# A change to a kernel

A Trainium2 kernel in raw Bass. Each change is traced through the code before it is run; then its result is given, and at the end why.

## The inputs

From the reference program:

~~~python
D_MODEL = 1024
BATCH = 1
SEQ = 512
DEPTH = 1
DEC_BATCH = 8
DEC_SEQ = 1
PAST_LEN = 2048
PAGE_SIZE = 128
HEAD_DIM = 64
N_HEADS = D_MODEL // HEAD_DIM
N_KV = 4
HPG = N_HEADS // N_KV
CMP_STRIDE = 16
CMP_BLOCK = 2 * CMP_STRIDE
CMP_HIDDEN = HEAD_DIM
SEL_BLOCK = 64
N_SELECT = 16
WINDOW = 512
Q_BLOCK = 128
S5_WIDTH = D_MODEL // 2
S5_CH = 16
S5_GROUPS = S5_WIDTH // S5_CH
S5_STATE = 64
D_FF = 4 * D_MODEL
D_Q = N_HEADS * HEAD_DIM
D_KV = N_KV * HEAD_DIM
D_IN = D_Q + 6 * D_KV + 3 * N_HEADS + S5_WIDTH + 2 * D_MODEL
SPLITS = [D_Q, D_Q + 6 * D_KV, D_Q + 6 * D_KV + 3 * N_HEADS, D_Q + 6 * D_KV + 3 * N_HEADS + S5_WIDTH]
EPS = 1e-6
NEG = -1e30
FORCE = 1e4
WIN_CACHE = min(WINDOW, PAST_LEN)
N_PAGES = PAST_LEN // PAGE_SIZE
N_PHYS = DEC_BATCH * N_PAGES + max(1, (DEC_BATCH * N_PAGES) // 4)
kernel_name = 'nsa_s5_gated_hybrid_step'
~~~

The reference program's inputs, by name, type and shape:

~~~text
x_prompt: float32 [1, 512, 1024]
x_sample: float32 [8, 1, 1024]
cache_kv_cmp: float32 [160, 128, 2, 4, 64]
cache_kv_slc: float32 [160, 128, 2, 4, 64]
state_kv_win: float32 [8, 512, 2, 4, 64]
state_s5: float32 [8, 32, 64, 2]
page_table: int32 [8, 16]
norm_mix_pre: float32 [1024]
norm_mix_post: float32 [1024]
norm_mlp_pre: float32 [1024]
norm_mlp_post: float32 [1024]
w_in: float32 [1024, 5168]
cmp_pe_k: float32 [32, 64]
cmp_w1_k: float32 [32, 64, 64]
cmp_w2_k: float32 [64, 64]
cmp_pe_v: float32 [32, 64]
cmp_w1_v: float32 [32, 64, 64]
cmp_w2_v: float32 [64, 64]
s5_a_re: float32 [32, 64]
s5_a_im: float32 [32, 64]
s5_log_dt: float32 [32]
s5_b_re: float32 [32, 64, 16]
s5_b_im: float32 [32, 64, 16]
s5_c_re: float32 [32, 16, 64]
s5_c_im: float32 [32, 16, 64]
s5_d: float32 [512]
s5_w_glu: float32 [512, 512]
s5_b_glu: float32 [512]
w_branch_nsa: float32 [1024, 1024]
w_branch_s5: float32 [512, 1024]
w_out: float32 [1024, 1024]
w_mlp_up: float32 [1024, 4096]
w_mlp_down: float32 [4096, 1024]
~~~

## The kernel

This version passes the check below. Parts that the changes do not touch are left out, as marked.

~~~python
from contextlib import ExitStack
import numpy as np
import concourse.bass as bass
from concourse import mybir
ALU = mybir.AluOpType
ACT = mybir.ActivationFunctionType
AX = mybir.AxisListType.X
F32 = mybir.dt.float32
BF16 = mybir.dt.bfloat16
I32 = mybir.dt.int32
P = 128
D = 1024
KD = D // P
T = 512
TT = T // P
NB = 8
NT = T + NB
HALF = NT // 2
PAGE = 128
N_PAGES = 16
N_PHYS = 160
NG, HPG, DH = 4, 4, 64
NH = NG * HPG
KVW = 2 * NG * DH
STRIDE = 16
NCH = N_PAGES * PAGE // STRIDE
NC = NCH - 1
NCP = T // STRIDE - 1
SELB = 64
NSEL = 33
TOPK = 16
WIN = 512
G5, N5, C5 = 32, 64, 16
NST = G5 // 2
FF = 4096
KF = FF // P
EPS = 1e-6
NEG = -1e30
FORCE = 1e4
C_KV = 1024
C_GN = C_KV + 3 * KVW
C_U = C_GN + 3 * NH
C_GM = C_U + 512
TWO_PI = 2.0 * np.pi
RND = 12582912.0
SLOT = 4096
NS = 3
CO_ID = 0
CO_MASK = CO_ID + P
CO_CMASK = CO_MASK + P
CO_ROWV = CO_CMASK + TT * NCP
CO_HSUM = CO_ROWV + TT
CO_HSUMT = CO_HSUM + 32
CO_BM = CO_HSUMT + P
CO_BMT = CO_BM + NB
CO_HM = CO_BMT + P
CO_ROW = CO_HM + NH
CO_N = CO_ROW + 2
def shape_constants():
    c = np.zeros((P, CO_N), np.float32)
    i = np.arange(P)
    c[:, CO_ID:CO_ID + P] = np.eye(P)
    c[:, CO_MASK:CO_MASK + P] = np.where(i[None, :] > i[:, None], NEG, 0)
    for t in range(TT):
        q = i + P * t
        ok = (16 * np.arange(NCP) + 31)[None, :] <= q[:, None]
        c[:, CO_CMASK + NCP * t:CO_CMASK + NCP * (t + 1)] = np.where(ok, 0, NEG)
        c[:, CO_ROWV + t] = q >= 31
    c[:, CO_HSUM:CO_HSUM + 32] = i[:, None] // HPG == np.arange(32)[None, :]
    c[:32, CO_HSUMT:CO_HSUMT + P] = i[None, :] // HPG == np.arange(32)[:, None]
    c[:, CO_BM:CO_BM + NB] = i[:, None] // NH == np.arange(NB)[None, :]
    c[:NB, CO_BMT:CO_BMT + P] = i[None, :] // NH == np.arange(NB)[:, None]
    c[:, CO_HM:CO_HM + NH] = i[:, None] % NH == np.arange(NH)[None, :]
    c[:, CO_ROW], c[:, CO_ROW + 1] = 2 * i, 2 * (i % 8)
    j = np.arange(NSEL)
    tie = np.broadcast_to((j[None, :] < j[:, None]).astype(np.float32), (32, NSEL, NSEL)).copy()
    return c, tie
def stream_plan():
    plan = [("win", (C_U, 512), 1)]
    plan += [("win", (C_KV + KVW * c, 512), 1) for c in range(3)]
    plan += [("win", (C_GN, 3 * NH), 1)]
    plan += [("q", (p,), 8) for p in range(2)]
    for b in range(NB):
        for half in range(2):
            plan.append(("cmp", (b, half), 1))
    plan += [("cmp", (NB, half), 1) for half in range(2)]
    for q in range(5):
        plan += [("page", (0, q, bh), 16 if q < 4 else 4) for bh in range(2)]
    for q in range(5):
        plan += [("page", (1, q, bh), 16 if q < 4 else 4) for bh in range(2)]
    plan += [("glu", (), 1)]
    plan += [("mix", (m,), 7) for m in range(KD)]
    plan += [("out", (m,), 1) for m in range(2)]
    plan += [("up", (m,), 1) for m in range(KF // 4)]
    plan += [("down", (m,), 1) for m in range(KD)]
    return plan
PLAN = stream_plan()
SLAB = {(k, a): n for n, (k, a, _) in enumerate(PLAN)}
GATHERED = [n for n, (k, a, _) in enumerate(PLAN) if (k == "cmp" and a[0] < NB) or (k == "page" and a[1] < 4)]
def landed_counts():
    counts, total = [], {}
    for n, (_, _, dmas) in enumerate(PLAN):
        key = (n % NS, n in GATHERED)
        total[key] = total.get(key, 0) + 16 * dmas
        counts.append(total[key])
    return counts
LANDED = landed_counts()
def projection_units():
    units = [("gemm", ("win", (C_U, 512)), m, P, ("u", m)) for m in range(4)]
    units += [("bb", ri, q) for ri in range(2) for q in range(4)]
    units += [("cc", ri, q) for ri in range(2) for q in range(4)]
    units += [("h0",), ("bus",)]
    rest = []
    prev = None
    for c in range(3):
        for m in range(4):
            rest.append(("gemm", ("win", (C_KV + KVW * c, 512)), m, P, ("kv", c, m)))
            if prev is not None:
                rest.append(("tr", *prev))
            prev = (c, m)
    rest.append(("tr", *prev))
    rest.append(("gemm", ("win", (C_GN, 3 * NH)), 0, 3 * NH, ("gn",)))
    rest.append(("gemm", ("q", (0,)), 0, P, ("q", 0)))
    rest.append(("trg",))
    rest += [("gemm", ("q", (i // 4,)), i % 4, P, ("q", i)) for i in range(1, 8)]
    return units, rest
HEAD_UNITS, REST_UNITS = projection_units()
N_UNITS_A = len(HEAD_UNITS) + len(REST_UNITS)
KV_TILES = [(c, m) for c in range(3) for m in range(4)]
def build(nc, a):
    with ExitStack() as ctx:
        def sb(name, shape, dt=F32):
            return ctx.enter_context(nc.sbuf_tensor(name, shape, dt))
        def sem(name):
            return ctx.enter_context(nc.semaphore(name))
        consts = sb("consts", [P, CO_N])
        idb = sb("idb", [P, P], BF16)
        maskb = sb("maskb", [P, P], BF16)
        pages = sb("pages", [P, NB * N_PAGES], I32)
        pages8 = sb("pages8", [P, NB], I32)
        row_kv = sb("row_kv", [P, 2, NB * N_PAGES], I32)
        row_cmp = sb("row_cmp", [P, 2, NB], I32)
        hT = sb("hT", [P, KD, NT])
        QO = sb("QO", [P, 2 * KD * NT])
        KVU = sb("KVU", [P, 12 * NT])
        kvs = sb("kvs", [NB, 3 * KVW])
        R = sb("R", [P, 16896])
        stream = sb("stream", [P, NS, SLOT])
        small = sb("small", [P, 1600])
        qT = QO[:, 0:KD * NT].rearrange("p (k t) -> p k t", t=NT)
        oT = QO[:, KD * NT:].rearrange("p (k t) -> p k t", t=NT)
        kT = KVU[:, 0:4 * NT].rearrange("p (k t) -> p k t", t=NT)
# ... lines 153 to 156 left out
        def tiny(n):
            used[0] += n
            assert used[0] <= 1600
            return small[:, used[0] - n:used[0]]
# ... lines 161 to 179 left out
        cmx, csm = tiny(NH), tiny(NH)
        PS = ctx.enter_context(nc.psum_tensor("PS", [P, 8, 512], F32))
        consts_in = sem("consts_in")
        x_in = sem("x_in")
        pages_in = sem("pages_in")
# ... lines 185 to 187 left out
        slab_in = [sem(f"slab_in{i}") for i in range(NS)]
        rows_in = [sem(f"rows_in{i}") for i in range(NS)]
        slab_used = sem("slab_used")
        act_ch = sem("act_ch")
        dve_ch = sem("dve_ch")
# ... lines 193 to 244 left out
        od_full = sem("od_full")
# ... lines 246 to 248 left out
        cs_done = sem("cs_done")
# ... lines 250 to 267 left out
        od_ready = sem("od_ready")
        s5_store = sem("s5_store")
        BBT = R[:, 0:4096].rearrange("p (r i c) -> p r i c", r=2, i=NST)
        CCT = R[:, 4096:8192].rearrange("p (r i c) -> p r i c", r=2, i=NST)
        BBP = R[:, 8192:12288].rearrange("p (r i c) -> p r i c", r=2, i=NST)
        CCP = R[:, 12288:16384].rearrange("p (r i c) -> p r i c", r=2, i=NST)
        TAB = R[:, 8192:16384].rearrange("p (s r i t) -> p s r i t", s=2, r=2, i=4)
        WK = R[:, 16384:16896]
        STO = R[0:9, 8192:12288].rearrange("p (i c r) -> p i c r", i=NST, r=2)
# ... lines 277 to 286 left out
        XT = R[:, 0:1536].rearrange("p (s c) -> p s c", s=3)
        w1c = R[:, 1536:3584].rearrange("p (k s h) -> p k s h", k=2, s=8)
        SH = R[:, 3584:4096]
        PRE = R[:, 4096:4608]
        GEL = R[:, 4608:5120]
        w2 = R[:, 5120:5184]
        peT = R[:, 5184:5216].rearrange("p (k s) -> p k s", k=2)
        kcT = R[:, 5216:7520].rearrange("p (b q n) -> p b q n", b=9, q=2)
        vc = R[:, 7520:9824].rearrange("p (b c) -> p b c", b=9)
        ROWSP = R[:, 9824:9824 + 6144].rearrange("p (w g s d) -> p w g s d", w=3, g=4, s=8)
        QP = R[:, 9824:11872].rearrange("p (q b c) -> p q b c", q=2, b=NB)
        SA = R[:, 11872:13921]
        SW = R[:, 13921:14434]
        SC = R[:, 14434:14563]
        IMP = R[0:32, 14564:14697]
        SSEL = R[0:32, 14700:14733]
        SELX = R[:, 14740:14773]
        GH = R[:, 14780:14828]
        CMPA = R[0:32, 14828:15917].rearrange("p (j i) -> p j i", j=NSEL)
        CMPB = R[0:32, 1536:2625].rearrange("p (j i) -> p j i", j=NSEL)
        TIE = R[0:32, 15917 - 0:15917 + 0]
        TIE = R[0:32, 2625:3714].rearrange("p (j i) -> p j i", j=NSEL)
        PTA = R[:, 1536:4096].rearrange("p (g c) -> p g c", c=P)
        PTN = R[0:NB, 4096:4352].rearrange("p (r c) -> p r c", r=2)
        PTC = R[:, 4352:4480]
        PNB = R[:, 4480:4496].rearrange("p (r b) -> p r b", r=2)
        PP = R[:, 9824:11872].rearrange("p (s r c) -> p s r c", s=2, r=2)
        PTP = R[:, 11872:13920].rearrange("p (s g c) -> p s g c", s=2, g=8)
        PTPC = R[:, 13920:14176].rearrange("p (s c) -> p s c", s=2)
        PCP = R[:, 14176:14176 + TT * NH * NCP].rearrange("p (t h n) -> p t h n", t=TT, h=NH)
# ... lines 317 to 325 left out
        fT = R[:, 0:KF * NT].rearrange("p (k t) -> p k t", t=NT)
        def slab(n):
            return stream[:, n % NS, :]
        def wait_slab(eng, n):
            eng.wait_ge((rows_in if n in GATHERED else slab_in)[n % NS], LANDED[n])
        def pair(u):
            return PS[:, 2 * (u % 2):2 * (u % 2) + 2, :]
        def halves(ap):
            return ap.rearrange("p (h t) -> p h t", h=2)
        UA = N_UNITS_A
        U_GLU = UA
        U_MIX = U_GLU + 4
        U_OUT = U_MIX + 4 * KD
        U_UP = U_OUT + 2 * KD
        U_DOWN = U_UP + KF
        RS = [(b, half, kind, s4) for b in range(NB + 1) for half in range(2) for kind in range(2) for s4 in range(4)]
        KR = [(q, b, p) for q in range(5) for b in range(NB) for p in range(2)]
        N_RS = len(RS)
        TASKS = [(t, p, h, j) for t in range(TT) for p in range(2) for h in range(HPG) for j in range(2)]
        NTK = len(TASKS)
        OUT_ORDER = [("g", 0)]
# ... lines 347 to 351 left out
        def _(sp):
            sp.dma_start(consts[:, :], a["consts"]).then_inc(consts_in, 16)
            sp.dma_start(xtm[:, 0:TT, :], a["x_prompt"].rearrange("o (t p) d -> p (o t) d", p=P)).then_inc(x_in, 16)
            sp.dma_start(xtm[0:NB, TT, :], a["x_sample"].rearrange("b o d -> (b o) d")).then_inc(x_in, 16)
            wq = a["w_in"].rearrange("(k p) c -> p k c", p=P)
            for n, (kind, arg, count) in enumerate(PLAN):
                if n in GATHERED:
                    continue
                if n >= NS:
                    sp.wait_ge(slab_used, n - NS + 1)
                S = slab(n)
                done = slab_in[n % NS]
                if kind == "win":
                    c0, w = arg
                    sp.dma_start(S[:, 0:KD * w].rearrange("p (k c) -> p k c", c=w),
                                 wq[:, :, c0:c0 + w]).then_inc(done, 16)
                elif kind == "q":
                    dst = S.rearrange("p (k h j d) -> p k h j d", k=KD, h=HPG, j=2)
                    for j in range(2):
                        for h in range(HPG):
                            c0 = ((2 * arg[0] + j) * HPG + h) * DH
                            sp.dma_start(dst[:, :, h, j, :], wq[:, :, c0:c0 + DH]).then_inc(done, 16)
                elif kind == "cmp":
                    for s_ in kv_store:
                        sp.wait_ge(s_, 16 * len(KV_TILES) // 4)
                    sp.dma_start(S[0:NCP + 1, :], a["kv_cmp_prompt"].rearrange(
                        "o (n f s) k g d -> f (o n) (s k g d)", f=2, s=8)[arg[1]]).then_inc(done, 16)
                elif kind == "page":
                    kv, q, bh = arg
                    dst = S.rearrange("p (b g c) -> p b g c", b=4, g=4)
                    for b4 in range(4):
                        src = a["state_kv_win"][4 * bh + b4].rearrange("(g t) k x d -> t k g (x d)", t=P)[:, kv]
                        sp.dma_start(dst[:, b4], src).then_inc(done, 16)
                elif kind == "glu":
                    sp.dma_start(S[:, 0:2048].rearrange("p (k c) -> p k c", k=4),
                                 a["s5_w_glu"].rearrange("(k p) c -> p k c", p=P)).then_inc(done, 16)
                elif kind == "mix":
                    c0 = arg[0] * P
                    dst = S[:, 0:3 * D].rearrange("p (w k c) -> p w k c", w=3, c=P)
                    for w in range(2):
                        sp.dma_start(dst[:, w], wq[:, :, C_GM + w * D + c0:C_GM + w * D + c0 + P]).then_inc(done, 16)
                    wn = a["w_branch_nsa"].rearrange("(q j h d) c -> q j d h c", q=2, j=2, h=HPG)
                    for q in range(2):
                        for j in range(2):
                            sp.dma_start(dst[64 * j:64 * j + 64, 2, 4 * q:4 * q + 4, :],
                                         wn[q, j][:, :, c0:c0 + P]).then_inc(done, 16)
                    sp.dma_start(S[:, 3 * D:3 * D + 512].rearrange("p (k c) -> p k c", c=P),
                                 a["w_branch_s5"].rearrange("(k p) c -> p k c", p=P)[:, :, c0:c0 + P]
                                 ).then_inc(done, 16)
                elif kind == "out":
                    sp.dma_start(S.rearrange("p (k c) -> p k c", c=512),
                                 a["w_out"].rearrange("(k p) c -> p k c", p=P)[:, :, 512 * arg[0]:512 * arg[0] + 512]
                                 ).then_inc(done, 16)
                elif kind == "up":
                    sp.dma_start(S.rearrange("p (k c) -> p k c", c=512),
# ... lines 407 to 412 left out
        ROWS = [P] * TT + [NB]
        N_PAR = 14
        NORM_UNITS = [(t, half) for t in range(5) for half in range(2)]
        @block.gpsimd
        def _(pool):
            n_ch = [0]
            def link(ins):
                n_ch[0] += 1
                ins.then_inc(pool_ch, 1)
                pool.wait_ge(pool_ch, n_ch[0])
# ... lines 423 to 428 left out
            for grp in range(4):
# ... lines 430 to 438 left out
                while m < T:
# ... lines 440 to 452 left out
                    if m < T:
# ... lines 454 to 457 left out
                        link(nc.gpsimd.tensor_tensor(ui[:, c], tp1[:, c], tp1[:, c], ALU.add))
                nc.gpsimd.tensor_copy(tp0[:, 0:1], ur[:, 0:1]).then_inc(table_ready, 1)
            pool.wait_ge(rows_ready, 1)
            cmp_rows = a["cache_kv_cmp"].rearrange("n (c s) k g d -> (n c) (s k g d)", s=8)
            slc_rows = a["cache_kv_slc"].rearrange("n t k g d -> (n t k) (g d)")
            for n in GATHERED:
                kind, arg, _ = PLAN[n]
                pool.wait_ge(slab_used, n - NS + 1)
                if kind == "cmp":
                    b, half = arg
                    pool.indirect_dma_start(slab(n), None, cmp_rows, bass.IndirectOffsetOnAxis(
                        ap=row_cmp[:, half, b:b + 1], axis=0)).then_inc(rows_in[n % NS], 16)
                    continue
                kv, q, bh = arg
                dst = slab(n).rearrange("p (b g c) -> p b g c", b=4, g=4)
                for b4 in range(4):
                    for g in range(4):
                        at = (4 * bh + b4) * N_PAGES + 4 * q + g
                        pool.indirect_dma_start(dst[:, b4, g, :], None, slc_rows, bass.IndirectOffsetOnAxis(
                            ap=row_kv[:, kv, at:at + 1], axis=0)).then_inc(rows_in[n % NS], 16)
            for n, (t, p, h, j) in enumerate(TASKS):
                head = (2 * p + j) * HPG + h
                pool.wait_ge(as_rec, n + 1)
                for r in range(2):
                    k = 2 * (n % 2) + r
# ... lines 483 to 485 left out
                ins.then_inc(as_p, 1)
            pool.wait_ge(copies, 16)
        @block.scalar
        def _(act):
            n_ch = [0]
            def link(ins):
                n_ch[0] += 1
                ins.then_inc(act_ch, 1)
                act.wait_ge(act_ch, n_ch[0])
            def par(dst, src):
                act.dma_start(dst, src, allow_slow_non_contiguous=True).then_inc(par_in, 16)
            act.dma_start(pages[:, :], a["page_table"].rearrange("b (o n) -> o (b n)", o=1).to_broadcast(
                [P, NB * N_PAGES])).then_inc(pages_in, 16)
# ... lines 499 to 516 left out
            def rms(src, junk_):
                for t, r in enumerate(ROWS):
                    link(nc.scalar.activation(junk_[0:r, :], src[0:r, t, :], ACT.Square,
                                              accum_out=ssq[0:r, t:t + 1]))
                nc.scalar.activation(ssq[:, 0:TT], ssq[:, 0:TT], ACT.Sqrt, scale=1.0 / D,
                                     bias=epsb[:, :])
                nc.scalar.activation(ssq[0:NB, TT:5], ssq[0:NB, TT:5], ACT.Sqrt, scale=1.0 / D,
                                     bias=epsb[0:NB, :]).then_inc(root_ready, 1)
# ... lines 525 to 624 left out
            def xt_evac(r, w):
                act.wait_ge(xt_full, r + 1)
                if r >= 3:
                    act.wait_ge(xt_used, r - 2)
                bank = 4 + r % 3 if r < N_RS else 6 + (r - N_RS) % 2
                nc.scalar.activation(XT[:, r % 3, 0:w], PS[:, bank, 0:w], ACT.Copy).then_inc(xt_ready, 1)
            def gelu(b):
                w = 4 * (NC if b < NB else NCP)
                act.wait_ge(pre_ready, b + 1)
                if b:
                    act.wait_ge(l2_full, b)
                nc.scalar.activation(GEL[:, 0:w], PRE[:, 0:w], ACT.Gelu_apprx_tanh).then_inc(gelu_ready, 1)
# ... lines 637 to 664 left out
            for t in range(TT):
# ... lines 666 to 744 left out
        def _(dve):
            n_ch = [0]
            def link(ins):
                n_ch[0] += 1
                ins.then_inc(dve_ch, 1)
                dve.wait_ge(dve_ch, n_ch[0])
            V = nc.vector
# ... lines 752 to 759 left out
                def evac(t):
                    for half in range(2):
                        v = first + 2 * t + half
                        w = ROWS[t]
                        dve.wait_ge(xnt_full, v + 1)
                        V.tensor_tensor(hT[:, 4 * half:4 * half + 4, P * t:P * t + w],
                                        PS[:, 4 + v % 4, 0:4 * w].rearrange("p (k c) -> p k c", k=4),
                                        gains[:, 4 * half:4 * half + 4].unsqueeze(2).to_broadcast([P, 4, w]),
                                        ALU.mult).then_inc(xnt_free, 1)
# ... lines 769 to 811 left out
            CR, CI = (x.unsqueeze(2).to_broadcast([P, NST, C5]) for x in (cor, coi))
# ... lines 813 to 824 left out
            def y_evac(q):
                dve.wait_ge(y_full, q + 1)
                V.scalar_tensor_tensor(uT[:, q, 0:T], uT[:, q, 0:T], s5d[:, q:q + 1], PS[:, 6, 0:T],
                                       ALU.mult, ALU.add)
                V.scalar_tensor_tensor(uT[:, q, T:NT], uT[:, q, T:NT], s5d[:, q:q + 1], PS[:, 7, 0:NB],
                                       ALU.mult, ALU.add).then_inc(y_free, 1)
# ... lines 831 to 872 left out
            def permute(w):
                b, half, kind = w // 4, w // 2 % 2, w % 2
                n = NCH if b < NB else NCP + 1
                s = SLAB[("cmp", (b, half))]
                if kind == 0:
                    wait_slab(dve, s)
                if w >= 3:
                    dve.wait_ge(xt_full, 4 * (w - 2))
                V.tensor_copy(ROWSP[0:n, w % 3], slab(s)[0:n].rearrange("p (s k g d) -> p k g s d", s=8, k=2, g=4)
                              [:, kind]).then_inc(perm_ready, 1)
            for w in range(4):
                permute(w)
            for b in range(NB + 1):
# ... lines 886 to 909 left out
                V.tensor_copy(vc[0:n - 1, b, :], PS[0:n - 1, 2 * (b % 2) + 1, 0:256]).then_inc(l2_ready, 1)
# ... lines 911 to 927 left out
            V.tensor_reduce(gd, GH.rearrange("p (h r) -> p r h", r=3), AX, ALU.add)
            V.reduce_max(dmx[:, 0:1], SC[:, 0:NC], AX, negate=True).then_inc(sc_max, 1)
            dve.wait_ge(sc_exp, 1)
            link(V.reciprocal(dinv[:, 0:1], dsm[:, 0:1]))
# ... lines 932 to 959 left out
            V.reduce_max(dmx[:, 2:3], SW[:, 1:513], AX, negate=True)
            V.reduce_max(dmx[:, 1:2], SA, AX, negate=True).then_inc(smax, 1)
            dve.wait_ge(sexp, 1)
            link(V.reciprocal(dinv[:, 1:3], dsm[:, 1:3]))
# ... lines 964 to 969 left out
            V.tensor_scalar(PNB[:, 1], consts[:, CO_BM:CO_BM + NB], SW[:, 512:513], None,
                            ALU.mult).then_inc(p_ready, 1)
            dve.wait_ge(od_full, 1)
            for p in range(2):
                for j in range(2):
                    rows = slice(64 * j, 64 * j + 64)
                    ins = V.tensor_copy(oT[rows, 4 * p:4 * p + 4, T:NT],
                                        PS[rows, p, 0:P].rearrange("p (b x) -> p x b", x=NH)
                                        [:, 8 * p + 4 * j:8 * p + 4 * j + 4, :])
            ins.then_inc(od_ready, 1)
            for t in range(TT):
                dve.wait_ge(cs_full, t + 1)
                for j in range(2):
                    ins = V.tensor_tensor(PCP[:, t].rearrange("p (q j h) n -> p j q h n", q=2, j=2)[:, j],
                                          PS[:, t + 4 * j, 0:8 * NCP].rearrange("p (q h n) -> p q h n", q=2, h=HPG),
# ... lines 985 to 996 left out
            V.tensor_copy(csm[:, 0:1], cmx[:, 0:1]).then_inc(cs_done, 1)
# ... lines 998 to 1026 left out
            for m in range(KD):
                dve.wait_ge(pair_free, U_MIX + 4 * m + 4)
                A, B, N_, S_ = (mxb[:, m % 2, w, :] for w in range(4))
# ... lines 1030 to 1032 left out
            def post_norm(which, roots):
                dve.wait_ge(root_ready, roots + 1)
                dve.wait_ge(gain_in, 16 * (which + 1))
                V.reciprocal(rstd[:, 0:TT], ssq[:, 0:TT])
                link(V.reciprocal(rstd[0:NB, TT:5], ssq[0:NB, TT:5]))
                for t, r in enumerate(ROWS):
                    link(V.scalar_tensor_tensor(ytm[0:r, t, :], ytm[0:r, t, :], rstd[0:r, t:t + 1], gain[0:r, :],
                                                ALU.mult, ALU.mult))
                    V.tensor_tensor(x1[0:r, t, :], x1[0:r, t, :], ytm[0:r, t, :], ALU.add).then_inc(x1_ready, 1)
# ... lines 1042 to 1049 left out
        def _(pe):
            M = nc.tensor.matmul
            def tp(out, in_, rows=P):
                return nc.tensor.transpose(out, in_, ident[0:rows, 0:rows])
            def norm_transposes(first, src):
                for v0, (t, half) in enumerate(NORM_UNITS):
                    v = first + v0
                    r = ROWS[t]
                    pe.wait_ge(xn_ready, first // 2 + t + 1)
                    if v >= 4:
                        pe.wait_ge(xnt_free, v - 3)
                    for k in range(4):
                        ins = tp(PS[:, 4 + v % 4, r * k:r * k + r],
                                 src[0:r, t % 2, P * (4 * half + k):P * (4 * half + k) + P], r)
                    ins.then_inc(xnt_full, 1)
            def open_pair(u):
                if u >= 2:
                    pe.wait_ge(pair_free, u - 1)
            def gemm(u, lhs, rhs, w=P):
                n = len(lhs)
                for hf in range(2):
                    for k in range(n):
                        ins = M(pair(u)[0:w, hf, 0:HALF], lhs[k], rhs[k][:, HALF * hf:HALF * hf + HALF],
                                start=(k == 0), stop=(k == n - 1))
                return ins
            def back(u, src, w=P):
                for t in range(TT):
                    tp(pair(u)[:, 0, w * t:w * t + w], src[0:w, P * t:P * t + P], w)
                return tp(pair(u)[0:NB, 1, 0:w], src[0:w, T:NT], w)
# ... lines 1079 to 1085 left out
            def projection(u, unit):
# ... lines 1087 to 1089 left out
                if kind == "gemm":
# ... lines 1091 to 1094 left out
                    S = slab(n)[:, 0:KD * width].rearrange("p (k c) -> p k c", c=width)
# ... lines 1096 to 1194 left out
            def layer1(r):
                b, half, kind, s4 = RS[r]
                n = 4 * (NCH if b < NB else NCP + 1)
                pe.wait_ge(xt_ready, r + 1)
                if b >= 2 and r % 16 == 0:
                    pe.wait_ge(l2_ready, b - 1)
                ins = M(PS[:, 2 * (b % 2) + kind, 0:n], w1c[:, kind, 4 * half + s4, :], XT[:, r % 3, 0:n],
                        start=(half == 0 and s4 == 0), stop=(half == 1 and s4 == 3))
                ins.then_inc(xt_used, 1)
                if r % 16 == 15:
                    pe.wait_ge(xt_used, r + 1)
                    pe.sem_inc(acc_full, 1)
            def layer2(b):
                n = NC if b < NB else NCP
                pe.wait_ge(gelu_ready, b + 1)
                M(PS[0:64, 2 * (b % 2), 0:4 * n], w2[0:64, :], GEL[0:64, 0:4 * n], start=True, stop=True)
                for g in range(4):
                    ins = M(PS[0:n, 2 * (b % 2) + 1, 64 * g:64 * g + 64], GEL[64:128, n * g:n * g + n], w2[64:128, :],
                            start=True, stop=True)
                ins.then_inc(l2_full, 1)
# ... lines 1215 to 1225 left out
            BP = [(b, p) for b in range(NB) for p in range(2)]
# ... lines 1227 to 1231 left out
            M(PS[:, 4, 0:3 * NH], consts[0:NB, CO_BMT:CO_BMT + P], gs8[0:NB, :], start=True,
              stop=True).then_inc(sc_full, 1)
            def key_t(r):
                q, b, p = KR[r]
                n = SLAB[("page", (0, q, b // 4))]
                if p == 0 and b % 4 == 0:
                    wait_slab(pe, n)
                S = slab(n).rearrange("p (b g c) -> p b g c", b=4, g=4)
                pe.wait_ge(xt_ready, N_RS + max(0, r - 1))
                for g in range(4):
                    ins = tp(PS[:, 6 + r % 2, P * g:P * g + P], S[:, b % 4, g, P * p:P * p + P])
                ins.then_inc(xt_full, 1)
                if p == 1 and b % 4 == 3:
                    pe.wait_ge(xt_full, N_RS + r + 1)
                    pe.sem_inc(slab_used, 1)
            def key_s(r):
                q, b, p = KR[r]
                pe.wait_ge(xt_ready, N_RS + r + 1)
                if r == 64:
                    pe.wait_ge(sc_max, 1)
                ins = M(PS[:, q, :], QP[:, p, b, :], XT[:, (N_RS + r) % 3, :],
                        start=(b == 0 and p == 0), stop=(b == NB - 1 and p == 1))
                ins.then_inc(xt_used, 1)
                if r % 16 == 15:
                    pe.wait_ge(xt_used, N_RS + r + 1)
                    pe.sem_inc(s_full, 1)
            for r in range(len(KR) + 1):
# ... lines 1259 to 1262 left out
                if r == 32:
                    pe.wait_ge(pc_ready, 1)
                    M(PS[0:32, 5, 0:NC], consts[:, CO_HSUM:CO_HSUM + 32], SC[:, 0:NC], start=True,
                      stop=True).then_inc(imp_full, 1)
                if r == 56:
                    pe.wait_ge(sel_ready, 1)
                    M(PS[:, 5, 0:NSEL], consts[0:32, CO_HSUMT:CO_HSUMT + P], SSEL, start=True,
                      stop=True).then_inc(selx_full, 1)
            pe.wait_ge(p_ready, 1)
            for v in range(6):
# ... lines 1273 to 1284 left out
            for p in range(2):
                for r in range(2):
                    c0 = KVW * (1 + r) + 256 + P * p
                    M(PS[:, p, 0:P], kvs[:, c0:c0 + P], PTN[:, r, :], start=(r == 0), stop=False)
                for b in range(NB):
                    c = NH * b + 8 * p
                    M(PS[:, p, c:c + 8], vc[0:NC, b, P * p:P * p + P], PTC[0:NC, c:c + 8], start=False, stop=False)
            for q in range(5):
                for b in range(NB):
                    n = SLAB[("page", (1, q, b // 4))]
                    if b % 4 == 0:
                        wait_slab(pe, n)
                    S = slab(n).rearrange("p (b g c) -> p b g c", b=4, g=4)
                    for g in range(4):
                        for p in range(2):
                            c = NH * b + 8 * p
                            ins = M(PS[:, p, c:c + 8], S[:, b % 4, g, P * p:P * p + P], PTA[:, 4 * q + g, c:c + 8],
                                    start=False, stop=(q == 4 and b == NB - 1 and g == 3))
                    if b % 4 == 3:
                        ins.then_inc(slab_used, 1)
            pe.wait_ge(slab_used, SLAB[("page", (1, 4, 1))] + 1)
            pe.sem_inc(od_full, 1)
            pe.wait_ge(od_ready, 1)
            for t in range(TT):
                for p in range(2):
                    for j in range(2):
                        rows = slice(64 * j, 64 * j + 64)
                        for h in range(HPG):
                            c = NCP * (HPG * p + h)
                            ins = M(PS[:, t + 4 * j, c:c + NCP], qT[rows, 4 * p + h, P * t:P * t + P],
                                    kcT[rows, NB, p, 0:NCP], start=True, stop=True)
                ins.then_inc(cs_full, 1)
            pe.wait_ge(cs_done, 1)
            def scores(n):
                t, p, h, j = TASKS[n]
                rows = slice(64 * j, 64 * j + 64)
                if n >= 2:
                    pe.wait_ge(as_exp, n - 1)
                for r in range(2):
                    bank = 1 + 2 * (n % 2) + r
                    M(PS[:, bank, 0:P * (t + 1)], qT[rows, 4 * p + h, P * t:P * t + P],
                      kT[rows, 2 * r + p, 0:P * (t + 1)], start=True, stop=False)
                    ins = M(PS[:, bank, P * t:P * t + P], idb[:, :], maskb[:, :], start=False, stop=True)
                ins.then_inc(as_full, 1)
            def probs(n):
                t, p, h, j = TASKS[n]
                pe.wait_ge(as_p, n + 1)
                if n >= 1:
                    pe.wait_ge(at_a, n)
                    pe.wait_ge(at_d, n)
                for r in range(2):
                    for k in range(t + 1):
                        tp(PS[:, 5 + r, P * k:P * k + P], PP[:, n % 2, r, P * k:P * k + P])
                tp(PS[0:NCP, 0, 0:P], PCP[:, t, (2 * p + j) * HPG + h, :]).then_inc(at_full, 1)
            def values(n):
                t, p, h, j = TASKS[n]
# ... lines 1341 to 1363 left out
            S = slab(n)[:, 0:2048].rearrange("p (k c) -> p k c", k=4)
# ... lines 1365 to 1370 left out
            for m in range(KD):
                n = SLAB[("mix", (m,))]
                wait_slab(pe, n)
                S = slab(n)[:, 0:3 * D].rearrange("p (w k c) -> p w k c", w=3, c=P)
# ... lines 1375 to 1387 left out
            def out_units(base, key, kt, per, src, stage):
                for i, (kind, m) in enumerate(OUT_ORDER):
                    u = base + i
                    open_pair(u)
                    if kind == "g":
                        n = SLAB[(key, (m // per,))]
                        wait_slab(pe, n)
                        S = slab(n).rearrange("p (k c) -> p k c", k=kt)
# ... lines 1396 to 1407 left out
            for m in range(KF):
# ... lines 1409 to 1412 left out
                S = slab(n).rearrange("p (k c) -> p k c", k=KD)
# ... lines 1414 to 1421 left out
INPUTS = ["x_prompt", "x_sample", "cache_kv_cmp", "cache_kv_slc", "state_kv_win", "state_s5", "page_table",
# ... lines 1423 to 1426 left out
KVS = (2, NG, DH)
OUTPUTS = [("y_prompt", (1, T, D)), ("y_sample", (NB, 1, D)),
# ... lines 1429 to 1432 left out
def kernel(**inputs):
# ... lines 1434 to 1436 left out
    consts, tie = shape_constants()
# ... lines 1438 to 1440 left out
    for name, v in given.items():
        arrays[f"in_{name}"] = v
        aps[name] = nc.dram_tensor(f"in_{name}", v.shape, mybir.dt.from_np(v.dtype), kind="ExternalInput").ap()
    for name, shape in OUTPUTS:
        aps[name] = nc.dram_tensor(f"out_{name}", shape, F32, kind="ExternalOutput").ap()
# ... lines 1446 to 1449 left out
~~~

## The check

Each version is built for the chip and then run in the instruction-level simulator with its race detector on. The run must end, and the outputs must be finite and agree with the reference within bounds. A version can fail by a data race, a semaphore race, a deadlock, NaN or inf, wrong values, a read of memory that it has not written, or a refusal by the build. The simulator fills memory that was never written with NaN and refuses most reads of bytes that still belong to an earlier tile.

## Change 1, to the kernel above

~~~diff
--- before.py
+++ after.py
@@ -55,7 +55,8 @@
 CO_BMT = CO_BM + NB
 CO_HM = CO_BMT + P
 CO_ROW = CO_HM + NH
-CO_N = CO_ROW + 2
+CO_GM16 = CO_ROW + 2
+CO_N = CO_GM16 + 4 * NB
 def shape_constants():
     c = np.zeros((P, CO_N), np.float32)
     i = np.arange(P)
@@ -72,39 +73,38 @@
     c[:NB, CO_BMT:CO_BMT + P] = i[None, :] // NH == np.arange(NB)[:, None]
     c[:, CO_HM:CO_HM + NH] = i[:, None] % NH == np.arange(NH)[None, :]
     c[:, CO_ROW], c[:, CO_ROW + 1] = 2 * i, 2 * (i % 8)
+    c[:, CO_GM16:CO_GM16 + 4 * NB] = (np.arange(4 * NB) % NG)[None, :] == (i // HPG)[:, None]
     j = np.arange(NSEL)
     tie = np.broadcast_to((j[None, :] < j[:, None]).astype(np.float32), (32, NSEL, NSEL)).copy()
     return c, tie
 def stream_plan():
-    plan = [("win", (C_U, 512), 1)]
-    plan += [("win", (C_KV + KVW * c, 512), 1) for c in range(3)]
-    plan += [("win", (C_GN, 3 * NH), 1)]
-    plan += [("q", (p,), 8) for p in range(2)]
+    plan = [("win", (C_U, 512), 1, 0)]
+    plan += [("win", (C_KV + KVW * c, 512), 1, 0) for c in range(3)]
+    plan += [("win", (C_GN, 3 * NH), 1, 0)]
+    plan += [("q", (p,), 8, 0) for p in range(2)]
     for b in range(NB):
-        for half in range(2):
-            plan.append(("cmp", (b, half), 1))
-    plan += [("cmp", (NB, half), 1) for half in range(2)]
-    for q in range(5):
-        plan += [("page", (0, q, bh), 16 if q < 4 else 4) for bh in range(2)]
-    for q in range(5):
-        plan += [("page", (1, q, bh), 16 if q < 4 else 4) for bh in range(2)]
-    plan += [("glu", (), 1)]
-    plan += [("mix", (m,), 7) for m in range(KD)]
-    plan += [("out", (m,), 1) for m in range(2)]
-    plan += [("up", (m,), 1) for m in range(KF // 4)]
-    plan += [("down", (m,), 1) for m in range(KD)]
+        plan += [("cmp", (b, half), 0, 1) for half in range(2)]
+    plan += [("cmp", (NB, half), 1, 0) for half in range(2)]
+    for q in range(4):
+        plan += [("kpage", (q, bh), 8, 8) for bh in range(2)]
+    plan += [("winrows", (0, bh), 4, 0) for bh in range(2)]
+    plan += [("winrows", (1, bh), 4, 0) for bh in range(2)]
+    plan += [("vpage", (b,), 8, 8) for b in range(NB)]
+    plan += [("glu", (), 1, 0)]
+    plan += [("mix", (m,), 7, 0) for m in range(KD)]
+    plan += [("out", (m,), 1, 0) for m in range(2)]
+    plan += [("up", (m,), 1, 0) for m in range(KF // 4)]
+    plan += [("down", (m,), 1, 0) for m in range(KD)]
     return plan
 PLAN = stream_plan()
-SLAB = {(k, a): n for n, (k, a, _) in enumerate(PLAN)}
-GATHERED = [n for n, (k, a, _) in enumerate(PLAN) if (k == "cmp" and a[0] < NB) or (k == "page" and a[1] < 4)]
-def landed_counts():
-    counts, total = [], {}
-    for n, (_, _, dmas) in enumerate(PLAN):
-        key = (n % NS, n in GATHERED)
-        total[key] = total.get(key, 0) + 16 * dmas
-        counts.append(total[key])
+SLAB = {(k, a): n for n, (k, a, _, _) in enumerate(PLAN)}
+def landed_counts(who):
+    counts, total = [], [0] * NS
+    for n, entry in enumerate(PLAN):
+        total[n % NS] += 16 * entry[2 + who]
+        counts.append(total[n % NS])
     return counts
-LANDED = landed_counts()
+LANDED = [landed_counts(0), landed_counts(1)]
 def projection_units():
     units = [("gemm", ("win", (C_U, 512)), m, P, ("u", m)) for m in range(4)]
     units += [("bb", ri, q) for ri in range(2) for q in range(4)]
@@ -266,6 +266,9 @@
         f_ready = sem("f_ready")
         tie_in = sem("tie_in")
         od_ready = sem("od_ready")
+        kz_ready = sem("kz_ready")
+        ot_ready = sem("ot_ready")
+        ot_full = sem("ot_full")
         s5_store = sem("s5_store")
         BBT = R[:, 0:4096].rearrange("p (r i c) -> p r i c", r=2, i=NST)
         CCT = R[:, 4096:8192].rearrange("p (r i c) -> p r i c", r=2, i=NST)
@@ -310,6 +313,11 @@
         PTN = R[0:NB, 4096:4352].rearrange("p (r c) -> p r c", r=2)
         PTC = R[:, 4352:4480]
         PNB = R[:, 4480:4496].rearrange("p (r b) -> p r b", r=2)
+        OD = R[0:NH, 9824:11872].rearrange("p (x d) -> p x d", d=DH)
+        OE = R[0:NH, 11872:13920].rearrange("p (x d) -> p x d", d=DH)
+        OS = R[0:NH, 16092:16604].rearrange("p (b d) -> p b d", d=DH)
+        KCZ = R[:, 15968:16092].rearrange("p (q j n) -> p q j n", q=2, j=2)
+        KZ = R[:, 0:4096].rearrange("p (j k t) -> p j k t", j=2, k=4)
         PP = R[:, 9824:11872].rearrange("p (s r c) -> p s r c", s=2, r=2)
         PTP = R[:, 11872:13920].rearrange("p (s g c) -> p s g c", s=2, g=8)
         PTPC = R[:, 13920:14176].rearrange("p (s c) -> p s c", s=2)
@@ -326,8 +334,15 @@
         fT = R[:, 0:KF * NT].rearrange("p (k t) -> p k t", t=NT)
         def slab(n):
             return stream[:, n % NS, :]
+        def slab_page(kind, arg, x):
+            if kind == "kpage":
+                return (4 * arg[1] + x // 4) * N_PAGES + 4 * arg[0] + x % 4
+            return arg[0] * N_PAGES + x
         def wait_slab(eng, n):
-            eng.wait_ge((rows_in if n in GATHERED else slab_in)[n % NS], LANDED[n])
+            if PLAN[n][2]:
+                eng.wait_ge(slab_in[n % NS], LANDED[0][n])
+            if PLAN[n][3]:
+                eng.wait_ge(rows_in[n % NS], LANDED[1][n])
         def pair(u):
             return PS[:, 2 * (u % 2):2 * (u % 2) + 2, :]
         def halves(ap):
@@ -354,8 +369,10 @@
             sp.dma_start(xtm[:, 0:TT, :], a["x_prompt"].rearrange("o (t p) d -> p (o t) d", p=P)).then_inc(x_in, 16)
             sp.dma_start(xtm[0:NB, TT, :], a["x_sample"].rearrange("b o d -> (b o) d")).then_inc(x_in, 16)
             wq = a["w_in"].rearrange("(k p) c -> p k c", p=P)
-            for n, (kind, arg, count) in enumerate(PLAN):
-                if n in GATHERED:
+            slc = a["cache_kv_slc"].rearrange("n t k g d -> n t (k g d)")
+            sp.wait_ge(pages_in, 16 * (1 + N_PAGES))
+            for n, (kind, arg, count, _) in enumerate(PLAN):
+                if count == 0:
                     continue
                 if n >= NS:
                     sp.wait_ge(slab_used, n - NS + 1)
@@ -376,12 +393,20 @@
                         sp.wait_ge(s_, 16 * len(KV_TILES) // 4)
                     sp.dma_start(S[0:NCP + 1, :], a["kv_cmp_prompt"].rearrange(
                         "o (n f s) k g d -> f (o n) (s k g d)", f=2, s=8)[arg[1]]).then_inc(done, 16)
-                elif kind == "page":
-                    kv, q, bh = arg
+                elif kind == "winrows":
+                    kv, bh = arg
                     dst = S.rearrange("p (b g c) -> p b g c", b=4, g=4)
                     for b4 in range(4):
                         src = a["state_kv_win"][4 * bh + b4].rearrange("(g t) k x d -> t k g (x d)", t=P)[:, kv]
                         sp.dma_start(dst[:, b4], src).then_inc(done, 16)
+                elif kind in ("kpage", "vpage"):
+                    kv = int(kind == "vpage")
+                    dst = S.rearrange("p (x c) -> p x c", x=16)
+                    for x in range(0, 16, 2):
+                        at = slab_page(kind, arg, x)
+                        v = sp.value_load(pages[0:1, at:at + 1], min_val=0, max_val=N_PHYS - 1)
+                        sp.dma_start(dst[:, x, :], slc[bass.DynSlice(v, 1)].rearrange("o t c -> (o t) c")
+                                     [:, 256 * kv:256 * kv + 256]).then_inc(done, 16)
                 elif kind == "glu":
                     sp.dma_start(S[:, 0:2048].rearrange("p (k c) -> p k c", k=4),
                                  a["s5_w_glu"].rearrange("(k p) c -> p k c", p=P)).then_inc(done, 16)
@@ -460,21 +485,24 @@
             pool.wait_ge(rows_ready, 1)
             cmp_rows = a["cache_kv_cmp"].rearrange("n (c s) k g d -> (n c) (s k g d)", s=8)
             slc_rows = a["cache_kv_slc"].rearrange("n t k g d -> (n t k) (g d)")
-            for n in GATHERED:
-                kind, arg, _ = PLAN[n]
+            for n, (kind, arg, _, count) in enumerate(PLAN):
+                if count == 0:
+                    continue
                 pool.wait_ge(slab_used, n - NS + 1)
                 if kind == "cmp":
                     b, half = arg
                     pool.indirect_dma_start(slab(n), None, cmp_rows, bass.IndirectOffsetOnAxis(
                         ap=row_cmp[:, half, b:b + 1], axis=0)).then_inc(rows_in[n % NS], 16)
                     continue
-                kv, q, bh = arg
-                dst = slab(n).rearrange("p (b g c) -> p b g c", b=4, g=4)
-                for b4 in range(4):
-                    for g in range(4):
-                        at = (4 * bh + b4) * N_PAGES + 4 * q + g
-                        pool.indirect_dma_start(dst[:, b4, g, :], None, slc_rows, bass.IndirectOffsetOnAxis(
-                            ap=row_kv[:, kv, at:at + 1], axis=0)).then_inc(rows_in[n % NS], 16)
+                kv = int(kind == "vpage")
+                dst = slab(n).rearrange("p (x c) -> p x c", x=16)
+                for x in range(1, 16, 2):
+                    at = slab_page(kind, arg, x)
+                    pool.indirect_dma_start(dst[:, x, :], None, slc_rows, bass.IndirectOffsetOnAxis(
+                        ap=row_kv[:, kv, at:at + 1], axis=0)).then_inc(rows_in[n % NS], 16)
+            pool.wait_ge(od_full, 1)
+            nc.gpsimd.memset(KZ[64:128, 0, :, :], 0.0)
+            nc.gpsimd.memset(KZ[0:64, 1, :, :], 0.0).then_inc(kz_ready, 1)
             for n, (t, p, h, j) in enumerate(TASKS):
                 head = (2 * p + j) * HPG + h
                 pool.wait_ge(as_rec, n + 1)
@@ -662,6 +690,10 @@
                     ins = nc.scalar.activation(PTN, PS[0:NB, bank, P:3 * P].rearrange("p (r c) -> p r c", r=2),
                                                ACT.Copy)
                 ins.then_inc(pt_ready, 1)
+            act.wait_ge(od_full, 1)
+            for j in range(2):
+                ins = nc.scalar.activation(KZ[64 * j:64 * j + 64, j], kT[64 * j:64 * j + 64, :, 0:T], ACT.Copy)
+            ins.then_inc(kz_ready, 1)
             for t in range(TT):
                 act.wait_ge(cs_max, t + 1)
                 nc.scalar.activation(PCP[:, t], PCP[:, t], ACT.Exp).then_inc(cs_exp, 1)
@@ -907,6 +939,12 @@
                     V.tensor_copy(kcT[64 * j:64 * j + 64, b, :, 0:n - 1],
                                   PS[0:64, 2 * (b % 2), 0:4 * (n - 1)].rearrange("p (q j n) -> p q j n", q=2, j=2)
                                   [:, :, j, :])
+                if b == NB:
+                    link(V.memset(KCZ, 0.0))
+                    for j in range(2):
+                        V.tensor_copy(KCZ[64 * j:64 * j + 64, :, j, :],
+                                      PS[0:64, 2 * (b % 2), 0:4 * NCP].rearrange("p (q j n) -> p q j n", q=2, j=2)
+                                      [:, :, j, :])
                 V.tensor_copy(vc[0:n - 1, b, :], PS[0:n - 1, 2 * (b % 2) + 1, 0:256]).then_inc(l2_ready, 1)
                 if b < NB:
                     permute(4 * b + 7)
@@ -970,18 +1008,19 @@
             V.tensor_scalar(PNB[:, 1], consts[:, CO_BM:CO_BM + NB], SW[:, 512:513], None,
                             ALU.mult).then_inc(p_ready, 1)
             dve.wait_ge(od_full, 1)
-            for p in range(2):
-                for j in range(2):
-                    rows = slice(64 * j, 64 * j + 64)
-                    ins = V.tensor_copy(oT[rows, 4 * p:4 * p + 4, T:NT],
-                                        PS[rows, p, 0:P].rearrange("p (b x) -> p x b", x=NH)
-                                        [:, 8 * p + 4 * j:8 * p + 4 * j + 4, :])
-            ins.then_inc(od_ready, 1)
+            own = consts[0:NH, CO_GM16:CO_GM16 + 4 * NB].unsqueeze(2).to_broadcast([NH, 4 * NB, DH])
+            V.tensor_tensor(OD, PS[0:NH, 0:4, :].rearrange("p b (x d) -> p (b x) d", d=DH), own, ALU.mult)
+            V.tensor_tensor(OE, PS[0:NH, 4:8, :].rearrange("p b (x d) -> p (b x) d", d=DH), own,
+                            ALU.mult).then_inc(od_ready, 1)
+            dve.wait_ge(od_ready, 1)
+            link(V.tensor_tensor(OD, OD, OE, ALU.add))
+            V.tensor_reduce(OS, OD.rearrange("p (b g) d -> p b d g", g=NG), AX, ALU.add).then_inc(ot_ready, 1)
             for t in range(TT):
                 dve.wait_ge(cs_full, t + 1)
                 for j in range(2):
                     ins = V.tensor_tensor(PCP[:, t].rearrange("p (q j h) n -> p j q h n", q=2, j=2)[:, j],
-                                          PS[:, t + 4 * j, 0:8 * NCP].rearrange("p (q h n) -> p q h n", q=2, h=HPG),
+                                          PS[:, t, 0:NH * NCP].rearrange("p (q h j n) -> p j q h n", q=2, h=HPG, j=2)
+                                          [:, j],
                                           consts[:, CO_CMASK + NCP * t:CO_CMASK + NCP * (t + 1)].unsqueeze(1)
                                           .unsqueeze(1).to_broadcast([P, 2, HPG, NCP]), ALU.add)
                 link(ins)
@@ -994,7 +1033,13 @@
                 link(V.scalar_tensor_tensor(csm, csm, consts[:, CO_ROWV + t:CO_ROWV + t + 1],
                                             gtm[:, t, 0:3 * NH:3], ALU.mult, ALU.mult))
                 link(V.tensor_tensor(PCP[:, t], PCP[:, t], csm.unsqueeze(2).to_broadcast([P, NH, NCP]), ALU.mult))
-            V.tensor_copy(csm[:, 0:1], cmx[:, 0:1]).then_inc(cs_done, 1)
+            dve.wait_ge(ot_full, 1)
+            for p in range(2):
+                for j in range(2):
+                    ins = V.tensor_copy(oT[64 * j:64 * j + 64, 4 * p:4 * p + 4, T:NT],
+                                        PS[0:DH, 4, 0:P].rearrange("p (b x) -> p x b", x=NH)
+                                        [:, 8 * p + 4 * j:8 * p + 4 * j + 4, :])
+            ins.then_inc(cs_done, 1)
             for n in range(NTK + 2):
                 if n < NTK:
                     t = TASKS[n][0]
@@ -1233,7 +1278,7 @@
               stop=True).then_inc(sc_full, 1)
             def key_t(r):
                 q, b, p = KR[r]
-                n = SLAB[("page", (0, q, b // 4))]
+                n = SLAB[("kpage", (q, b // 4)) if q < 4 else ("winrows", (0, b // 4))]
                 if p == 0 and b % 4 == 0:
                     wait_slab(pe, n)
                 S = slab(n).rearrange("p (b g c) -> p b g c", b=4, g=4)
@@ -1282,48 +1327,55 @@
                     ins = tp(PS[0:NB, bank, 2 * P:3 * P], PNB[:, 1])
                 ins.then_inc(pt_full, 1)
             pe.wait_ge(pt_ready, 6)
-            for p in range(2):
-                for r in range(2):
-                    c0 = KVW * (1 + r) + 256 + P * p
-                    M(PS[:, p, 0:P], kvs[:, c0:c0 + P], PTN[:, r, :], start=(r == 0), stop=False)
-                for b in range(NB):
-                    c = NH * b + 8 * p
-                    M(PS[:, p, c:c + 8], vc[0:NC, b, P * p:P * p + P], PTC[0:NC, c:c + 8], start=False, stop=False)
-            for q in range(5):
-                for b in range(NB):
-                    n = SLAB[("page", (1, q, b // 4))]
-                    if b % 4 == 0:
-                        wait_slab(pe, n)
-                    S = slab(n).rearrange("p (b g c) -> p b g c", b=4, g=4)
-                    for g in range(4):
-                        for p in range(2):
-                            c = NH * b + 8 * p
-                            ins = M(PS[:, p, c:c + 8], S[:, b % 4, g, P * p:P * p + P], PTA[:, 4 * q + g, c:c + 8],
-                                    start=False, stop=(q == 4 and b == NB - 1 and g == 3))
-                    if b % 4 == 3:
-                        ins.then_inc(slab_used, 1)
-            pe.wait_ge(slab_used, SLAB[("page", (1, 4, 1))] + 1)
+            def out_bank(r, b):
+                return PS[0:NH, 4 * r + b // 2, 256 * (b % 2):256 * (b % 2) + 256]
+            def new_token(r, b):
+                c0 = KVW * (1 + r) + 256
+                M(out_bank(r, b), PTN[:, r, NH * b:NH * b + NH], kvs[:, c0:c0 + 256], start=True, stop=False)
+            for b in range(NB):
+                n = SLAB[("winrows", (1, b // 4))]
+                if b % 4 == 0:
+                    wait_slab(pe, n)
+                S = slab(n).rearrange("p (b g c) -> p b g c", b=4, g=4)
+                new_token(1, b)
+                for g in range(4):
+                    ins = M(out_bank(1, b), PTA[:, 16 + g, NH * b:NH * b + NH], S[:, b % 4, g, :],
+                            start=False, stop=(g == 3))
+                if b % 4 == 3:
+                    ins.then_inc(slab_used, 1)
+            for b in range(NB):
+                n = SLAB[("vpage", (b,))]
+                new_token(0, b)
+                M(out_bank(0, b), PTC[0:NC, NH * b:NH * b + NH], vc[0:NC, b, :], start=False, stop=False)
+                wait_slab(pe, n)
+                S = slab(n).rearrange("p (x c) -> p x c", x=16)
+                for x in range(16):
+                    ins = M(out_bank(0, b), PTA[:, x, NH * b:NH * b + NH], S[:, x, :], start=False, stop=(x == 15))
+                ins.then_inc(slab_used, 1)
+            pe.wait_ge(slab_used, SLAB[("vpage", (NB - 1,))] + 1)
             pe.sem_inc(od_full, 1)
             pe.wait_ge(od_ready, 1)
             for t in range(TT):
                 for p in range(2):
-                    for j in range(2):
-                        rows = slice(64 * j, 64 * j + 64)
-                        for h in range(HPG):
-                            c = NCP * (HPG * p + h)
-                            ins = M(PS[:, t + 4 * j, c:c + NCP], qT[rows, 4 * p + h, P * t:P * t + P],
-                                    kcT[rows, NB, p, 0:NCP], start=True, stop=True)
+                    for h in range(HPG):
+                        c = 2 * NCP * (HPG * p + h)
+                        ins = M(PS[:, t, c:c + 2 * NCP], qT[:, 4 * p + h, P * t:P * t + P],
+                                KCZ[:, p].rearrange("p j n -> p (j n)"), start=True, stop=True)
                 ins.then_inc(cs_full, 1)
+            pe.wait_ge(ot_ready, 1)
+            for b in range(NB):
+                ins = tp(PS[0:DH, 4, NH * b:NH * b + NH], OS[:, b, :], NH)
+            ins.then_inc(ot_full, 1)
             pe.wait_ge(cs_done, 1)
+            pe.wait_ge(kz_ready, 2)
             def scores(n):
                 t, p, h, j = TASKS[n]
-                rows = slice(64 * j, 64 * j + 64)
                 if n >= 2:
                     pe.wait_ge(as_exp, n - 1)
                 for r in range(2):
                     bank = 1 + 2 * (n % 2) + r
-                    M(PS[:, bank, 0:P * (t + 1)], qT[rows, 4 * p + h, P * t:P * t + P],
-                      kT[rows, 2 * r + p, 0:P * (t + 1)], start=True, stop=False)
+                    M(PS[:, bank, 0:P * (t + 1)], qT[:, 4 * p + h, P * t:P * t + P],
+                      KZ[:, j, 2 * r + p, 0:P * (t + 1)], start=True, stop=False)
                     ins = M(PS[:, bank, P * t:P * t + P], idb[:, :], maskb[:, :], start=False, stop=True)
                 ins.then_inc(as_full, 1)
             def probs(n):
~~~

### Trace

1. The hunks, in order.
 - Constants: `CO_GM16` adds 32 columns, a head-to-group mask.
 - `PLAN`: four fields, SP and Pool counts; `kpage`, `winrows`, `vpage`; `LANDED` becomes two lists.
 - Semaphores `kz_ready`, `ot_ready`, `ot_full`.
 - Views in `R`: `OD`, `OE`, `OS`, `KCZ`, `KZ`.
 - `slab_page`, and `wait_slab` with up to two waits.
 - SP: `pages_in` wait, `value_load`, even pages. Pool: odd pages, two memsets of `KZ`.
 - ACT: two copies into `KZ`.
 - DVE: `KCZ` fill, masked `OD`/`OE`, reduction to `OS`, new PSUM layout for `PCP`, late copy to `oT`.
 - PE: key slab names, value sums in banks 0 to 7, `KCZ` scores, `OS` transposes into bank 4, full-partition `scores`.

2. Space. Printed tensors per partition: `consts` (698+32)*4=2920, two bf16 squares 512, index tensors 512+32+1024+64=1632, `hT` 16640, `QO` 33280, `KVU` 24960, `kvs` 6144, `R` 67584, `stream` 49152, `small` 6400. The sum is 209224 bytes, against about 208 KiB. It fits by about 3,600 bytes. Lines 153 to 156 are left out, so any further tensor there cannot be added up.

3. Slab counts. Keys used 10 slabs and still use 4*2+2=10; values used 10 and now use 2+8=10. A `kpage` slab gets eight DMAs on SP (x=0,2,..,14) and eight on Pool (x=1,..,15), 128 on each of `slab_in` and `rows_in`. Both issuers wait for `slab_used >= n-NS+1`, and `wait_slab` waits on both totals. `cmp` for b<8 has counts (0,1), so only `rows_in` is waited on. Each slot has at most one slab in flight, so no later slab can fill an earlier count.

4. Can SP's `pages_in` wait of 16*17=272 be unreachable? One printed DMA gives 16. `row_cmp` uses `2*(i%8)`, which suggests 16 pieces of eight partitions for `pages8`, but those ACT lines are left out. Nothing printed contradicts 272. SP's x and consts loads are issued before the wait, and ACT issues the pages itself, so no printed cycle appears.

5. Value sums. `out_bank(r,b)`: b=0 gives bank 4r columns 0:256, b=1 the same bank 256:512, b=7 bank 4r+3. Does b=1's `start=True` spoil b=0? The flag clears written-bits over the bank, not data (the Trainium skill, "PSUM — Partial Sum Buffer"). The sum for b=0 stopped before b=1 opens, so its data stands. `PTA[:, 16+g]` pairs with window rows and `PTA[:, x]` with page x, where `slab_page` gives b*16+x. For kpage, x=5, q=2, bh=1 gives (4+1)*16+8+1, the old index. The new product is [16,256], heads by (g d).

6. Mask. Columns of banks 0 to 3 split as 32 pieces of 64, piece 4b+g. `own` keeps piece%4 == head//4. `OD+OE`, then a sum over g, gives `OS[head,b,d]`. `OD` and `OE` reuse the `QP` and `SA` spaces, whose PE reads precede `od_full`. DVE waits for `od_ready`, raised by the second product, and the first precedes it in a strict FIFO.

7. `KZ` takes R 0:4096, over `XT` and `PTA`, whose last reads precede `od_full`. Pool zeroes the opposite halves, ACT fills the others; these are disjoint. PE waits for `kz_ready >= 2`, one increment from each engine. A Q7 core starts the second memset only after its share of the first, so the second's completion covers both. This closes.

8. `KCZ` is R 15968:16092, 2*2*31=124 columns. `ROWSP` ends at 9824+6144=15968, so the fill at b=8 misses it. The memset is linked before the copies, and `CMPA` ends at 15917. In the scores, c runs 0,62,..,434, ending at 496, inside a bank; the order (q h j n) matches DVE's new view.

9. Does `PCP` reach these views? `PCP` is R 14176 up to 14176+4*16*31=16160. `PCP[:, 3]` is 15664:16160, so it covers all of `KCZ` and the first 68 columns of `OS` (16092:16604). For `KCZ`, the only write into that part is DVE's at t=3, after `cs_full >= 4`. That increment is on the last matmul that reads `KCZ`, and matmuls complete in program order. So `KCZ` is safe.

10. The same question for `OS`. DVE's t=3, j=1 product writes heads 12 to 15 on all 128 partitions. Offset 16092-15664=428 is head 13, n=25. Its writes to heads 13 to 15 therefore hit `OS` columns 0:68 on rows 0:16: all of b=0 and four columns of b=1. The PE reader comes after the score loop:
`pe.wait_ge(ot_ready, 1)`, then `tp(PS[0:DH, 4, NH * b:NH * b + NH], OS[:, b, :], NH)`, and only the last carries `ot_full`.

11. What orders that read before the write? Values: `od_ready` 1, PE runs t=0..3 and `cs_full` goes 1,2,3,4 before any `OS` transpose. DVE raises `ot_ready`, then runs t=0 (`cs_full >= 1`), the middle trip t=2 (`>= 3`), and t=3 (`>= 4`). The wait `dve.wait_ge(ot_full, 1)` stands after the whole loop. ACT's `cs_exp` depends on DVE's `cs_max` and says nothing of PE. Left-out lines in the loop predate `ot_full` and the diff adds no wait to them. PE signals nothing between the fourth `cs_full` and `ot_full`. So the write and the b=0, b=1 reads are unordered. On a usual timeline PE would finish first, since DVE has three trips of work, so the values may well come out right; the ordering is still absent.

12. Remaining places. Bank 4 transposes follow `od_ready`, so `OE`'s PSUM read is over. DVE reads bank 4 after `ot_full`, while cs scores use banks 0 to 3. `scores` reuses bank 4 only after `cs_done`, raised by the last `oT` copy. Full-partition `qT` against `KZ` with zero halves gives the same sums. Part of `values` is left out.

13. Weighing. Counts, layouts and the other reuses close. The `OS`/`PCP[:, 3]` overlap on rows 0:16, columns 16092:16160 has no edge between PE's read and DVE's write on any schedule. The forecast is a data race reported there, with unseen `pages_in` and space lines as lesser doubts.

Verdict before the run: it fails with a data race (chance of passing: 12 in 100).

### Result

The version failed with a data race.

~~~text
RaceCondition: Single-core race (core 0)
WRITE(R) without proper synchronization with prior op READ(R) which is PE instruction #2249, but this WRITE is only synchronized with PE instructions through #2248.
Prior Instruction I-10176 :  PE Matmult wait:S[ot_ready]>=1 out=[dt.float32@PS_set+2048:[[4096, 64], [1, 16]]] in=[dt.float32@consts_set:[[730, 16], [1, 16]], dt.float32@R_set+16092:[[16896, 16], [1, 64]]] start_tensor_calc=True stop_tensor_calc=True is_transpose=True tile_size=(32, 64) tile_position=(0, 0) 
Current Instruction I-6226 : DVE TensorTensor out=[dt.float32@R_set+15788:[[16896, 128], [248, 2], [1, 124]]] in=[dt.float32@PS_set+1567:[[4096, 128], [62, 8], [1, 31]], dt.float32@consts_set+349:[[730, 128], [0, 2], [0, 4], [1, 31]]] op=AluOpType.add  update:S[dve_ch]++1
Prior Instruction Traceback:
  File
~~~

## Why change 1 failed

Another version passed the same check. Against the failing version:

~~~diff
--- before.py
+++ after.py
@@ -307,7 +307,6 @@
         GH = R[:, 14780:14828]
         CMPA = R[0:32, 14828:15917].rearrange("p (j i) -> p j i", j=NSEL)
         CMPB = R[0:32, 1536:2625].rearrange("p (j i) -> p j i", j=NSEL)
-        TIE = R[0:32, 15917 - 0:15917 + 0]
         TIE = R[0:32, 2625:3714].rearrange("p (j i) -> p j i", j=NSEL)
         PTA = R[:, 1536:4096].rearrange("p (g c) -> p g c", c=P)
         PTN = R[0:NB, 4096:4352].rearrange("p (r c) -> p r c", r=2)
@@ -315,8 +314,8 @@
         PNB = R[:, 4480:4496].rearrange("p (r b) -> p r b", r=2)
         OD = R[0:NH, 9824:11872].rearrange("p (x d) -> p x d", d=DH)
         OE = R[0:NH, 11872:13920].rearrange("p (x d) -> p x d", d=DH)
-        OS = R[0:NH, 16092:16604].rearrange("p (b d) -> p b d", d=DH)
-        KCZ = R[:, 15968:16092].rearrange("p (q j n) -> p q j n", q=2, j=2)
+        OS = R[0:NH, 16160:16672].rearrange("p (b d) -> p b d", d=DH)
+        KCZ = R[:, 16672:16796].rearrange("p (q j n) -> p q j n", q=2, j=2)
         KZ = R[:, 0:4096].rearrange("p (j k t) -> p j k t", j=2, k=4)
         PP = R[:, 9824:11872].rearrange("p (s r c) -> p s r c", s=2, r=2)
         PTP = R[:, 11872:13920].rearrange("p (s g c) -> p s g c", s=2, g=8)
~~~

The message pairs PE #2249 with the DVE add of the compressed-score loop. PE's instruction, `tp(PS[0:DH, 4, NH * b:NH * b + NH], OS[:, b, :], NH)` at b=0, reads R from 16092 on 16 partitions.

DVE writes from 15788 = 14176 + 3*496 + 4*31, which is `PCP[:, 3]`, j=1. Its runs are 15788:15912 and 16036:16160. The second covers 16092:16160, 68 columns of `OS`: all 64 of b=0 and four of b=1.

DVE's last wait on PE is `dve.wait_ge(cs_full, t + 1)` at 4. The last score matmul, just before the transposes, meets it; this fits "only synchronized with PE instructions through #2248". `dve.wait_ge(ot_full, 1)` comes after the loop. The rule comes from the message and code: a write needs a wait that covers another engine's earlier read of the same bytes.

The repair's `OS = R[0:NH, 16160:16672]` starts where `PCP` ends. That removes the shared bytes, a real cure. Moving `KCZ` was not needed: its last reader carries the fourth `cs_full`. Dropping the empty `TIE` line is inert.

The Trainium skill calls unsynced concurrent access to one memory a real hazard, so a late PE could transpose scores. PE normally runs well ahead of DVE here, so harm on a chip is possible but not shown (not run).

The trace in hindsight. Steps 10 and 11 decided it: the 68-column overlap and the missing edge after the fourth `cs_full` match the message exactly.

Step 9 is false in "the only write into that part is DVE's at t=3": ACT's `nc.scalar.activation(PCP[:, t], PCP[:, t], ACT.Exp)` and DVE's later multiply by `csm` also write it. All come after the add, so `KCZ` stays safe. Step 10 is false in "j=1 product": the instruction is `ALU.add`.

The passing version settles step 2's fit and step 4's reachable 272; both had rested on left-out lines. Step 11 also leaned on unseen loop lines, and the message confirms no edge there.

To carry over. When new views are carved from a shared scratch buffer, compute the end of every multi-dimensional view, here `PCP`'s last t block. For each overlap, find the wait that covers the last read, not merely an earlier instruction on the same engine.
